# A change to a kernel

A Trainium2 kernel in Tile. Each change is traced through the code before it is run; then its result is given, and at the end why.

## The inputs

From the reference program:

~~~python
D_MODEL = 1024
BATCH = 1
SEQ = 256
DEPTH = 2
CHUNK = 64
LRU_WIDTH = D_MODEL // 2
LRU_BLOCKS = 8
LRU_BLOCK_DIM = LRU_WIDTH // LRU_BLOCKS
CONV_WIDTH = 4
LRU_C = 8.0
SB_HEADS = 8
SB_HEAD_DIM = (D_MODEL - LRU_WIDTH) // SB_HEADS
SB_WIDTH = SB_HEADS * SB_HEAD_DIM
MIX_WIDTH = LRU_WIDTH + SB_WIDTH
IN_WIDTH = 2 * LRU_WIDTH + 3 * SB_WIDTH
Q_BLOCK = 128
D_FF = 3 * D_MODEL
N_EXPERTS = 8
TOP_K = 2
EXPERT_BLOCK = 256
N_DENSE = (DEPTH + 1) // 2
N_MOE = DEPTH // 2
NORM_EPS = 1e-6
kernel_name = 'hymba_rglru_stickbreaking_moe_trunk'
_drawn_inputs = setup_inputs
def setup_inputs(seed: int = 0) -> dict:
    key = jax.random.key(seed)
    ks = jax.random.split(key, 24)
    f32 = jnp.float32
    nrm = lambda k, shp, sc: jax.random.normal(k, shp, f32) * sc
    a0 = jax.random.uniform(ks[9], (DEPTH, LRU_WIDTH), f32, 0.9, 0.999)
    sig = a0 ** (1.0 / LRU_C)
    lru_lambda = jnp.log(sig) - jnp.log1p(-sig)
    return {
        'x': nrm(ks[0], (BATCH, SEQ, D_MODEL), 1.0),
        'mix_norm': 1.0 + nrm(ks[1], (DEPTH, D_MODEL), 0.01),
        'w_in': nrm(ks[2], (DEPTH, D_MODEL, IN_WIDTH), D_MODEL ** -0.5),
        'conv_w': nrm(ks[3], (DEPTH, CONV_WIDTH, LRU_WIDTH), CONV_WIDTH ** -0.5),
        'conv_b': nrm(ks[4], (DEPTH, LRU_WIDTH), 0.01),
        'w_rgate': nrm(ks[5], (DEPTH, LRU_BLOCKS, LRU_BLOCK_DIM, LRU_BLOCK_DIM), LRU_BLOCK_DIM ** -0.5),
        'b_rgate': nrm(ks[6], (DEPTH, LRU_BLOCKS, LRU_BLOCK_DIM), 0.01),
        'w_igate': nrm(ks[7], (DEPTH, LRU_BLOCKS, LRU_BLOCK_DIM, LRU_BLOCK_DIM), LRU_BLOCK_DIM ** -0.5),
        'b_igate': nrm(ks[8], (DEPTH, LRU_BLOCKS, LRU_BLOCK_DIM), 0.01),
        'lru_lambda': lru_lambda,
        'lru_out_norm': 1.0 + nrm(ks[10], (DEPTH, LRU_WIDTH), 0.01),
        'sb_out_norm': 1.0 + nrm(ks[11], (DEPTH, SB_WIDTH), 0.01),
        'w_out': nrm(ks[12], (DEPTH, MIX_WIDTH, D_MODEL), MIX_WIDTH ** -0.5),
        'ffn_norm': 1.0 + nrm(ks[13], (DEPTH, D_MODEL), 0.01),
        'dense_w_gate': nrm(ks[14], (N_DENSE, D_MODEL, D_FF), D_MODEL ** -0.5),
        'dense_w_up': nrm(ks[15], (N_DENSE, D_MODEL, D_FF), D_MODEL ** -0.5),
        'dense_w_down': nrm(ks[16], (N_DENSE, D_FF, D_MODEL), D_FF ** -0.5),
        'router_w': nrm(ks[17], (N_MOE, D_MODEL, N_EXPERTS), D_MODEL ** -0.5),
        'moe_w_gate': nrm(ks[18], (N_MOE, N_EXPERTS, D_MODEL, D_FF), D_MODEL ** -0.5),
        'moe_w_up': nrm(ks[19], (N_MOE, N_EXPERTS, D_MODEL, D_FF), D_MODEL ** -0.5),
        'moe_w_down': nrm(ks[20], (N_MOE, N_EXPERTS, D_FF, D_MODEL), D_FF ** -0.5),
        'final_norm': 1.0 + nrm(ks[21], (D_MODEL,), 0.01),
    }
def setup_inputs(seed=0):
    import zlib
    import numpy as np
    out = dict(_drawn_inputs(seed))
    spreads = {}
    factors = {'mix_norm': 3.086,
     'b_rgate': 8.0,
     'b_igate': 8.0,
     'lru_out_norm': 6.894,
     'sb_out_norm': 7.732,
     'ffn_norm': 4.482,
     'final_norm': 5.49}
    for name, (base, spread) in spreads.items():
        noise = np.random.default_rng([zlib.crc32(name.encode()), seed]).standard_normal(out[name].shape)
        drawn = base * np.exp(spread * noise) if base else spread * noise
        out[name] = __import__('jax').numpy.asarray(drawn.astype(out[name].dtype))
    for name, factor in factors.items():
        out[name] = (out[name] * factor).astype(out[name].dtype)
    return out
~~~

## The kernel

This version passes the check below. Parts that the changes do not touch are left out, as marked.

~~~python
import math
import concourse.bass as bass
import concourse.tile as tile
from concourse import mybir
from concourse._compat import with_exitstack
F32 = mybir.dt.float32
F32R = mybir.dt.float32r
BF16 = mybir.dt.bfloat16
I32 = mybir.dt.int32
AF = mybir.ActivationFunctionType
OP = mybir.AluOpType
AX = mybir.AxisListType
PSUM = bass.MemoryType.PSUM
P = 128
D = 1024
KC = D // P
SEQ = 256
NB = SEQ // P
# ... lines 19 to 23 left out
FF = 3072
# ... lines 25 to 27 left out
E = 8
EPS = 1e-6
NEG = -1.0e30
RING = 8
# ... lines 32 to 34 left out
TILES = (3, 3, 3, 3, 3, 2, 2, 2)
PLACES = (0, 5, 1, 6, 2, 3, 7, 4)
FEW = TILES.index(2)
TT = max(TILES)
CAP = 32 * TT
QN = 4
QW = D // QN
ES = FF // D
@with_exitstack
def trunk(ctx, tc, x, mix_norm, w_in, conv_w, conv_b, w_rgate, b_rgate, w_igate, b_igate, lru_lambda,
# ... lines 45 to 47 left out
    ACT, DVE, POOL, PE = nc.scalar, nc.vector, nc.gpsimd, nc.tensor
    const = ctx.enter_context(tc.tile_pool(name="const", bufs=1))
    ring = ctx.enter_context(tc.tile_pool(name="ring", bufs=RING))
    wsp = tc.alloc_tile_pool(name="wsp", bufs=PIECES, side="right", reuse_waits="tile")
# ... lines 52 to 66 left out
    def slot_of_ring():
        pool = ring
        if more_ring:
            at = count[0] % (RING + sum(n for _, _, n in more_ring))
# ... lines 71 to 75 left out
    def load(blocks, between=None):
        t = slot_of_ring()
        at = 0
# ... lines 79 to 97 left out
    def piece(halves, i):
        r = halves[i // 2][:, i % 2 * 1024:(i % 2 + 1) * 1024]
        hi = wsp.tile([P, 1024], F32R, tag="whi", name="whi")
        lo = wsp.tile([P, 1024], F32R, tag="wlo", name="wlo")
        ACT.activation(hi, r, AF.Copy)
        DVE.tensor_tensor(lo, r, hi.bitcast(F32), op=OP.subtract)
        return hi, lo
    def piece_cols(halves, f):
        r = halves[f // 2].rearrange("p (k f) -> p k f", f=256)[:, :, f % 2 * P:(f % 2 + 1) * P]
        hi = wsp.tile([P, 1024], F32R, tag="whi", name="whi")
        lo = wsp.tile([P, 1024], F32R, tag="wlo", name="wlo")
# ... lines 109 to 113 left out
        PE.matmul(ps, sh, mh, start=start, stop=False)
        PE.matmul(ps, sh, ml, start=False, stop=False)
        PE.matmul(ps, sl, mh, start=False, stop=stop)
    tpool = tc.alloc_tile_pool(name="rows", bufs=1, side="right", reuse_waits="tile")
    setup = tc.alloc_tile_pool(name="setup", bufs=1, reuse_waits="tile")
    xs = [const.tile([P, D], F32, name=f"x{tb}") for tb in range(NB)]
# ... lines 120 to 136 left out
    row0, r0 = {}, 0
# ... lines 138 to 143 left out
    POOL.iota(jp, pattern=[[1, P]], base=0, channel_multiplier=-1)
    jq = setup.tile([P, P], I32, name="jq")
    POOL.iota(jq, pattern=[[1, P]], base=0, channel_multiplier=1)
    ident = const.tile([P, P], F32, name="ident")
    DVE.tensor_scalar(ident, jp, 0.0, None, op0=OP.is_equal)
# ... lines 149 to 162 left out
    DVE.tensor_scalar(identb, jp, 0.0, None, op0=OP.is_equal)
# ... lines 164 to 168 left out
    pt = bank_w("gt")
# ... lines 170 to 178 left out
    def vectors():
        pt = bank_w("vt")
# ... lines 181 to 186 left out
        DVE.tensor_tensor(ab, lam, neg, op=OP.min)
        DVE.tensor_scalar(neg, neg, 0.0, None, op0=OP.max)
        ACT.activation(ex, ab, AF.Exp)
        POOL.tensor_scalar(q, ex, 2.0, None, op0=OP.add)
        DVE.reciprocal(q, q)
        POOL.tensor_tensor(q, q, ex, op=OP.mult)
        POOL.tensor_tensor(q2, q, q, op=OP.mult)
# ... lines 194 to 197 left out
        POOL.tensor_tensor(acc, acc, q, op=OP.mult)
        POOL.tensor_scalar(acc, acc, 2.0, None, op0=OP.mult)
        POOL.tensor_tensor(acc, acc, neg, op=OP.add)
        POOL.tensor_scalar(spc, acc, 4.0, None, op0=OP.mult)
    def rstd_of(ss, n, name):
        r = const.tile([P, n], F32, tag="rstd", name=name, bufs=6)
        POOL.tensor_scalar(r, ss, EPS, None, op0=OP.add)
        POOL.tensor_tensor(r, r, half[:, :n], op=OP.pow)
        return r
    def rstd_of_halves(ss0, ss1):
        r = const.tile([P, 1], F32, tag="rstdf", name="rstdf", bufs=2)
        POOL.tensor_scalar(r, ss0, ss1, EPS, op0=OP.add, op1=OP.add)
        POOL.tensor_tensor(r, r, half[:, :1], op=OP.pow)
        return r
    def rstd_rows(tb, junk):
        ss = const.tile([P, 1], F32, tag="ss", name="ss", bufs=2)
        ACT.activation(junk, xs[tb], AF.Square, scale=1.0 / 32.0, accum_out=ss)
# ... lines 215 to 217 left out
        DVE.tensor_tensor(lo, src, hi.bitcast(F32), op=OP.subtract)
    def transposed(tb, hf, quarter=None):
        pt = bank_w("ht")
# ... lines 221 to 224 left out
    class Norm:
        def __init__(self, name, layer, pool):
            self.hi = pool.tile([P, KC, SEQ], F32R, tag="thi", name="hhi", bufs=2)
            self.lo = pool.tile([P, KC, SEQ], F32R, tag="tlo", name="hlo", bufs=2)
# ... lines 229 to 245 left out
    BLOCKS = [(tb, hf) for tb in range(NB) for hf in range(2)]
# ... lines 247 to 260 left out
    def mixer(layer, pool, norm, first, late):
        wi = w_in[layer]
        hhi, hlo, rs = norm.hi, norm.lo, norm.rs
# ... lines 264 to 272 left out
        for tb in range(NB):
            ps = bank_a("vps")
# ... lines 275 to 288 left out
        for tb in range(NB):
# ... lines 290 to 296 left out
        class Proj:
            def __init__(self, c0):
                self.raw = [load(b) for b in cols_by_half(wi, c0)]
            def chunk(self, f):
                hi, lo = piece_cols(self.raw, f)
# ... lines 302 to 314 left out
        def gates(c):
            ps = bank_w("gates")
# ... lines 317 to 337 left out
        yhi = norm.pool.tile([P, KC, SEQ], F32R, tag="thi", name="yhi", bufs=2)
        ylo = norm.pool.tile([P, KC, SEQ], F32R, tag="tlo", name="ylo", bufs=2)
# ... lines 340 to 363 left out
        def transposes(hd):
            pt = bank_w("wt")
# ... lines 366 to 373 left out
        def values(c):
            ps = bank_w("av")
# ... lines 376 to 381 left out
            ACT.activation(sq[:, c], ps[:, :SEQ], AF.Square, scale=inv)
            ACT.activation(yhi[:, CC + c], ps[:, :SEQ], AF.Copy, scale=gv)
            DVE.scalar_tensor_tensor(ylo[:, CC + c], ps[:, :SEQ], gv, yhi[:, CC + c].bitcast(F32),
                                     op0=OP.mult, op1=OP.subtract)
        sq = gi
        def stats(sq, name):
            pq = bank_w(name)
            for c in range(1, CC):
                POOL.tensor_tensor(sq[:, 0], sq[:, 0], sq[:, c], op=OP.add)
            for tb in range(NB):
                PE.matmul(pq[:, tb:tb + 1], sq[:, 0, tb * P:(tb + 1) * P], ones[:, 0:1], start=True, stop=True)
            ms = const.tile([P, NB], F32, tag="ms", name="ms", bufs=2)
            DVE.tensor_copy(ms, pq[:, :NB])
            return rstd_of(ms, NB, name)
        def lru_out(c, acc):
            g1, t = xp[:, c, 4:], th[:, c]
            DVE.tensor_tensor(g1, acc, rB, op=OP.mult)
            ACT.activation(t, g1, AF.Square)
            POOL.tensor_scalar(t, t, 0.044715, 1.0, op0=OP.mult, op1=OP.add)
            POOL.tensor_tensor(t, t, g1, op=OP.mult)
            ACT.activation(t, t, AF.Sigmoid, scale=2.0 * (2.0 / math.pi) ** 0.5)
            POOL.tensor_tensor(g1, g1, xc[:, c], op=OP.mult)
            DVE.tensor_tensor(g1, g1, t, op=OP.mult)
            gv = vec("gl", layer, c)
            ACT.activation(yhi[:, c], g1, AF.Copy, scale=gv)
            DVE.scalar_tensor_tensor(ylo[:, c], g1, gv, yhi[:, c].bitcast(F32), op0=OP.mult, op1=OP.subtract)
            ACT.activation(th[:, c], g1, AF.Square, scale=inv)
# ... lines 409 to 412 left out
        for c in range(CC):
            acc = pj.chunk(c)
            DVE.tensor_tensor(qT[:, c], acc[:, None, :].to_broadcast([P, 2, SEQ]), rM, op=OP.mult)
# ... lines 416 to 436 left out
        out_proj(1, out_pieces(layer, 1), yhi, ylo, r, None,
                 lambda tb: r.append(stats(gi, "rb") if tb == 0 else stats(th, "rl")))
        return yhi, ylo, r[1:]
# ... lines 440 to 442 left out
    def out_proj(grp, pcs, yhi, ylo, r, hook, before=None):
        def part(ps, tb, hf, i):
            k = grp * CC + i
            t = slice(tb * P, (tb + 1) * P)
            w = slice(hf * 512, (hf + 1) * 512)
            mm3(ps, yhi[:, k, t], ylo[:, k, t], pcs[i][0][:, w], pcs[i][1][:, w], i == 0, i == 3)
        def update(ps, tb, hf):
            w = slice(hf * 512, (hf + 1) * 512)
            DVE.scalar_tensor_tensor(xs[tb][:, w], ps, r[0][:, tb:tb + 1], xs[tb][:, w], op0=OP.mult, op1=OP.add)
        for tb in range(NB):
            for hfs in ((0, 1),) if hook is None or tb == 0 else ((0,), (1,)):
                pss = [bank_a("po") for _ in hfs]
                for i in range(4):
                    for hf, ps in zip(hfs, pss):
                        part(ps, tb, hf, i)
# ... lines 458 to 461 left out
                for hf, ps in zip(hfs, pss):
                    update(ps, tb, hf)
                    if hook:
                        hook(2 * tb + hf, 4)
    class Stream:
        def __init__(self, sources):
            self.sources, self.raw, self.n, self.ready = list(sources), [None, None], 0, []
        def take(self, n=1, ahead=PIECES - 2):
            if n == 1:
                ahead = min(ahead, max(2, (4 * len(self.sources) - self.n) // 4))
            while len(self.ready) < n + ahead and (self.n % 4 or self.n // 4 < len(self.sources)):
# ... lines 473 to 475 left out
                self.ready.append(piece(self.raw, self.n % 4))
# ... lines 477 to 481 left out
    def plan(jobs):
        yield "g", jobs[0], 0
        for at, job in enumerate(jobs):
            for s in range(NS):
# ... lines 486 to 490 left out
                elif at + 1 < len(jobs):
                    yield "g", jobs[at + 1], 0
                yield "last" if s + 1 == NS and at + 1 == len(jobs) else "d", job, s
    def ffn_slabs(jobs):
        for name, job, s in plan(jobs):
            if name in "gu":
                yield cols(job.wg if name == "g" else job.wu, s * FS)
            else:
                yield rows_by_half(job.wd, s * FS) if name == "last" and job.nt == 1 else rows(job.wd, s * FS)
    class Rows:
        def __init__(self, nt, wg, wu, wd, scales=None):
            self.nt, self.wg, self.wu, self.wd, self.scales = nt, wg, wu, wd, scales
    def swiglu(pool, jobs, extra, stream=None):
        pending = []
        def hooks(name, job, s, i):
            if (name == "g" or name == "d" and s == NS - 2 and job is jobs[-1]) and i == 1 and pending:
                turned.append(turn(*pending.pop(), name == "d"))
            extra(name, job, s, i)
        stream = stream or Stream(ffn_slabs(jobs))
        def up(job, s, name):
            ps = [bank_w(name) for _ in range(job.nt)]
            def part(i, n, p):
                for j in range(2):
                    k = i * 2 + j
                    t = slice(n * P, (n + 1) * P)
                    c = slice(j * 512, (j + 1) * 512)
                    mm3(ps[n], job.hi[:, k, t], job.lo[:, k, t], p[0][:, c], p[1][:, c], k == 0, k == KC - 1)
            if s == 0 and name == "g" and job.nt > 1:
                pcs = stream.take(4, PIECES - 4)
                for n in range(job.nt):
                    for i in range(4):
                        part(i, n, pcs[i])
                        hooks("first", job, n, i)
            else:
                for i in range(4):
# ... lines 526 to 528 left out
                    hooks(name, job, s, i)
            return ps
        def gate(job, s):
            acts = []
            for n, p in enumerate(up(job, s, "g")):
                a = pool.tile([P, FS], F32, tag="act", name="act", bufs=job.nt)
                ACT.activation(a, p, AF.Silu, scale=job.scales[n] if job.scales else 1.0)
                acts.append(a)
            return acts
        def turn(job, acts, spare):
            nt = job.nt
            if nt == 1 and spare:
                t = pool.tile([P, KC, P], F32R, tag="ehi", name="ahl", bufs=1)
# ... lines 542 to 545 left out
            for n in range(nt):
                pt = bank_w("at")
                for f in range(FC):
                    PE.transpose(pt[:, f * P:(f + 1) * P], acts[n][:, f * P:(f + 1) * P], ident)
                t = slice(n * P, (n + 1) * P)
                split_out(ahi[:, :, t], alo[:, :, t], pt.rearrange("p (k t) -> p k t", k=FC))
            return ahi, alo
        def down(job, s, last, ahi, alo):
# ... lines 554 to 556 left out
            def part(f, n, hf, p, q):
                t = slice(n * P, (n + 1) * P)
                c = slice(q * 512, (q + 1) * 512)
                mm3(job.accs[n][hf], ahi[:, f, t], alo[:, f, t], p[0][:, c], p[1][:, c],
                    s == 0 and f == 0, s == NS - 1 and f == FC - 1)
            if last and nt > 1:
                pcs = stream.take(4, PIECES - 4)
                for n in range(nt):
                    for hfs in ((0,), (1,)) if n else ((0, 1),):
                        for f in range(FC):
                            for hf in hfs:
                                part(f, n, hf, pcs[f], hf)
                                hooks("last", job, 2 * n + hf, f)
                        for hf in hfs:
                            hooks("last", job, 2 * n + hf, FC)
            elif last:
                for i in range(4):
# ... lines 574 to 576 left out
                    hooks("last", job, s, i)
            else:
                for f in range(FC):
# ... lines 580 to 583 left out
                    hooks("d", job, s, f)
        def times(job, acts, ups):
            for a, b, q in zip(acts, ups, range(job.nt)):
                if job.scales:
                    DVE.scalar_tensor_tensor(a, b, job.scales[q], a, op0=OP.mult, op1=OP.mult)
                else:
                    DVE.tensor_tensor(a, a, b, op=OP.mult)
        turned = []
        for name, job, s in plan(jobs):
            if name == "g":
                acts = gate(job, s)
            elif name == "u":
                times(job, acts, up(job, s, "u"))
                pending.append((job, acts))
            else:
                down(job, s, name == "last", *turned.pop(0))
    def dense(job, pool, stream, late, hook):
        def hooks(name, job, s, i):
            if name == "first" and s == 0 and i == 0:
                late()
            if name == "first" and s + 1 == NB and i == 3:
# ... lines 605 to 607 left out
            if name == "last":
                if i == FC:
                    tb, hf = BLOCKS[s]
                    w = slice(hf * 512, (hf + 1) * 512)
                    DVE.tensor_tensor(xs[tb][:, w], xs[tb][:, w], job.accs[tb][hf], op=OP.add)
                hook(s, i)
        swiglu(pool, [job], hooks, stream)
    class Route:
        def __init__(self, j, layer, pool, tpool, grow):
            self.grow, self.g, self.pool = grow, (lambda k: vec("ffn", layer, k)), pool
            scratch = tpool.tile([P, 2, CC, P], F32, tag="bd", name="scratch").rearrange("p a b c -> p (a b c)")
            square = lambda i: scratch[:, i * E * E:(i + 1) * E * E].rearrange("p (a b) -> p a b", b=E)
            self.rw, self.tie = (square(i) for i in range(2))
            self.cmp = scratch[:, 2 * E * E:4 * E * E].rearrange("p (s a b) -> p s a b", s=2, b=E)
            self.lT = [scratch[:E, 512 + tb * P:512 + (tb + 1) * P] for tb in range(NB)]
            POOL.dma_start(self.rw, router_w[j].rearrange("(k p) e -> p k e", p=P))
            POOL.iota(self.tie, pattern=[[-1, E], [1, E]], base=0, channel_multiplier=0,
# ... lines 625 to 632 left out
            self.hb = [pool.tile([P, 3, D], BF16, name="hb", bufs=2) for _ in range(NB)]
            self.hT = tpool.tile([P, NB, KC, P], F32, tag="thi", name="hT", bufs=2)
            self.h = tpool.tile([P, NB, D], F32, tag="tlo", name="hrow", bufs=2)
            self.ss = [const.tile([P, 4], F32, tag="ssf", name="ssf", bufs=2) for _ in range(NB)]
            self.rs, self.pl = [], []
# ... lines 638 to 640 left out
            POOL.iota(self.slot, pattern=[[1, P]], base=0, channel_multiplier=0, allow_small_or_imprecise_dtypes=True)
            self.pos = pool.tile([P, NB, E], F32, name="pos", bufs=1)
            self.steps = [pool.tile([P, E, E], F32, name=f"step{i}", bufs=1) for i in range(3)]
            for t, pattern in zip(self.steps, ([[1, E], [0, E]], [[0, E], [1, E]], [[-1, E], [1, E]])):
                POOL.iota(t, pattern=pattern, base=0, channel_multiplier=0, allow_small_or_imprecise_dtypes=True)
            DVE.tensor_scalar(self.steps[2], self.steps[2], 0.0, None, op0=OP.is_lt)
        def turn(self, tb, hf, quick=False):
            banks = [transposed(tb, hf, h) for h in (0, 1)] if quick else [transposed(tb, hf)]
            for n, chunks in enumerate(banks):
                for k, chunk in chunks:
                    if n:
                        DVE.tensor_scalar(self.hT[:, tb, k], chunk, self.g(k), None, op0=OP.mult)
                    else:
                        ACT.activation(self.hT[:, tb, k], chunk, AF.Copy, scale=self.g(k))
        def square(self, tb, hf):
            w = slice(hf * 512, (hf + 1) * 512)
            ACT.activation(self.hb[tb][:, 2, w], xs[tb][:, w], AF.Square, scale=1.0 / 32.0,
                           accum_out=self.ss[tb][:, hf:hf + 1])
            if hf:
                self.rs.append(rstd_of_halves(self.ss[tb][:, 0:1], self.ss[tb][:, 1:2]))
        def row(self, tb, lo, hi):
            for hf in range(lo // 512, (hi - 1) // 512 + 1):
                a, b = max(lo, hf * 512), min(hi, hf * 512 + 512)
                DVE.scalar_tensor_tensor(self.h[:, tb, a:b], xs[tb][:, a:b], self.rs[tb],
                                         self.grow[hf][:, a - hf * 512:b - hf * 512], op0=OP.mult, op1=OP.mult)
        def part(self, i, tb, lo, hi):
            ACT.activation(self.hb[tb][:, i, lo:hi], self.h[:, tb, lo:hi], AF.Copy)
        def left(self, i, tb, lo, hi):
            h = self.h[:, tb, lo:hi]
            DVE.tensor_tensor(h, h, self.hb[tb][:, i, lo:hi], op=OP.subtract)
        def logits(self, tb):
            pl = bank_w("logit")
            for k in range(KC):
                PE.matmul(pl[:E, :P], self.rw[:, k], self.hT[:, tb, k], start=(k == 0), stop=(k == KC - 1))
            DVE.tensor_copy(self.lT[tb], pl[:E, :P])
            self.pl.append(pl)
        def choose(self, tb, between=()):
            pl, lg, between = self.pl[tb], self.lg[:, tb], iter(between)
            PE.transpose(pl[:, SEQ:SEQ + E], self.lT[tb], ident[:E, :E])
            next(between, lambda: None)()
            DVE.tensor_copy(lg, pl[:, SEQ:SEQ + E])
            next(between, lambda: None)()
            cmp, rank = self.cmp, self.rank[:, tb]
            lj = lg[:, None, :].to_broadcast([P, E, E])
            le = lg[:, :, None].to_broadcast([P, E, E])
# ... lines 686 to 689 left out
            DVE.tensor_reduce(rank, cmp.rearrange("p s a b -> p a s b"), axis=AX.XY, op=OP.add)
# ... lines 691 to 693 left out
        def places(self):
            pos, selb = self.pos, self.selb
            pp = bank_w("pos")
            PE.matmul(pp[:, 0:E], self.tri, selb[:, 0], start=True, stop=True)
            PE.matmul(pp[:, E:2 * E], self.tri, selb[:, 1], start=True, stop=False)
            PE.matmul(pp[:, E:2 * E], self.onesb, selb[:, 0], start=False, stop=True)
            DVE.scalar_tensor_tensor(pos.rearrange("p b e -> p (b e)"), pp[:, :2 * E], 1.0,
                                     self.sel.rearrange("p b e -> p (b e)"), op0=OP.add, op1=OP.mult)
            DVE.tensor_scalar(pos, pos, -1.0, None, op0=OP.add)
        def one_hot(self, pos, e, n=TILES[0]):
            oh = self.pool.tile([P, NB, CAP], BF16, name="oh", bufs=2)[:, :, :32 * n]
            for tb in range(NB):
                DVE.tensor_scalar(oh[:, tb], self.slot[:, :32 * n], pos[:, tb, e:e + 1], None, op0=OP.is_equal)
            return oh
        def hook(self, n, i):
            if (n, i) == (0, 4):
                self.square(0, 0)
            if (n, i) == (1, 4):
                self.square(0, 1)
            if (n, i) == (2, 1):
                self.turn(0, 0)
            if (n, i) == (2, 2):
                self.turn(0, 1)
            if (n, i) == (2, 3):
                self.row(0, 0, D)
            if (n, i) == (2, 4):
                self.part(0, 0, 0, 512)
                self.part(0, 0, 512, D)
                self.square(1, 0)
            if (n, i) == (3, 0):
                self.logits(0)
                self.left(0, 0, 0, 512)
                self.left(0, 0, 512, D)
            if (n, i) == (3, 1):
                self.choose(0)
                self.part(1, 0, 0, D)
            if (n, i) == (3, 2):
                self.turn(1, 0)
        def late(self):
# ... lines 733 to 739 left out
            self.square(1, 1)
            self.left(1, 0, 0, D)
            self.turn(1, 1, True)
            self.part(2, 0, 0, D)
# ... lines 744 to 751 left out
            self.oh = self.one_hot(self.pos, 0)
            left(1, 2)
            left(1, 3)
    def moe(j, pool, psum, route):
        lg, sel, selb, hb, rs, pos = route.lg, route.sel, route.selb, route.hb, route.rs, route.pos
# ... lines 757 to 763 left out
        count, key, rank, limit, number = (small(n, (E,)) for n in ("count", "key", "rank", "limit", "number"))
        place, picked = small("place", (E, E)), small("picked", (E, E))
        both = small("both", (2, E, E))
        numberi = pool.tile([P, E], I32, name="numberi", bufs=1)
        spos, sgate = small("spos", (NB, E)), small("sgate", (NB, E))
        row, column, before = route.steps
        def pick(to, of):
            DVE.tensor_tensor(picked, place, of, op=OP.mult)
            DVE.tensor_reduce(to, picked, axis=AX.X, op=OP.add)
        def places():
            pc = bank("w", "count")
            PE.matmul(pc[:, :E], onesb, selb[:, 0], start=True, stop=False)
            PE.matmul(pc[:, :E], onesb, selb[:, 1], start=False, stop=True)
            DVE.tensor_copy(count, pc[:, :E])
            DVE.tensor_copy(key, count)
            DVE.tensor_scalar(key[:, 0:1], count[:, 0:1], float(2 * SEQ), None, op0=OP.add)
            other = key[:, None, :].to_broadcast([P, E, E])
            own = key[:, :, None].to_broadcast([P, E, E])
# ... lines 782 to 784 left out
            DVE.tensor_reduce(rank, both.rearrange("p s a b -> p a s b"), axis=AX.XY, op=OP.add)
            DVE.tensor_tensor(place, rank[:, None, :].to_broadcast([P, E, E]), row, op=OP.is_equal)
            pick(number, column)
            DVE.tensor_copy(numberi, number)
            for tb in range(NB):
                pick(spos[:, tb], pos[:, tb, None, :].to_broadcast([P, E, E]))
            DVE.tensor_scalar(limit, rank, FEW - 0.5, 32.0, op0=OP.is_gt, op1=OP.mult)
            DVE.tensor_scalar(limit, limit, -1.0, float(CAP), op0=OP.mult, op1=OP.add)
            DVE.tensor_tensor(key, count, limit, op=OP.subtract)
            DVE.tensor_reduce(most, key, axis=AX.X, op=OP.max)
            DVE.tensor_scalar(most, most, 0.0, None, op0=OP.max)
            DVE.tensor_copy(mosti, most)
        def gates():
            for tb in range(NB):
                DVE.tensor_scalar(lg[:, tb], lg[:, tb], rs[tb], None, op0=OP.mult)
            DVE.tensor_reduce(nmax, lg, axis=AX.X, op=OP.max)
            DVE.tensor_scalar(nmax, nmax, -1.0, None, op0=OP.mult)
            for tb in range(NB):
                ACT.activation(gate[:, tb], lg[:, tb], AF.Exp, bias=nmax[:, tb:tb + 1])
            DVE.tensor_tensor(gate, gate, sel, op=OP.mult)
            DVE.tensor_reduce(den, gate, axis=AX.X, op=OP.add)
            DVE.reciprocal(den, den)
            for tb in range(NB):
                DVE.tensor_scalar(gate[:, tb], gate[:, tb], den[:, tb:tb + 1], None, op0=OP.mult)
            for tb in range(NB):
                pick(sgate[:, tb], gate[:, tb, None, :].to_broadcast([P, E, E]))
        def bank(tag, name, shape=(P, 512), dtype=F32):
            return psum.tile(list(shape), dtype, tag=tag, name=name, bufs=2)
        def lots(tag, name, tiles):
            banks = [bank(tag, name) for _ in range((tiles + 1) // 2)]
            return banks, [banks[t // 2][:, t % 2 * QW:(t % 2 + 1) * QW] for t in range(tiles)]
        def tiles_of(banks, tiles):
            for n, b in enumerate(banks):
                w = min(2, tiles - 2 * n) * QW
                yield b[:, :w], slice(2 * n * QW, 2 * n * QW + w)
        class Expert:
            def __init__(self, n, weights, pos, gate, e):
                self.n, self.weights, self.pos, self.scales, self.e = n, weights, pos, gate, e
                self.banks, self.acts, self.turned = {}, {}, {}
            def source(self, name, s):
                if callable(self.weights):
                    self.weights = self.weights()
                w = self.weights["gud".index(name)]
# ... lines 828 to 853 stand in the diff
                for b, at in tiles_of(self.banks["g"][0], self.n):
                    ACT.activation(a[:, at], b, AF.Silu)
                self.acts[s] = a
            def times(self, s):
                a = self.acts[s]
                for b, at in tiles_of(self.banks["u"][0], self.n):
                    DVE.tensor_tensor(a[:, at], a[:, at], b, op=OP.mult)
            def turn(self, s):
                a = self.acts.pop(s)
                aT = pool.tile([P, TT, 2, QN, 32], F32, name="aT", bufs=2)
                flat = aT.rearrange("p t c q n -> p (t c q n)")
                n = 2 * self.n
                for b in range((n + 3) // 4):
                    m = min(4, n - 4 * b)
                    pt = bank("w", "at")
                    for x in range(m):
                        y = 4 * b + x
                        PE.transpose(pt[:, x * P:(x + 1) * P], a[:, y * P:(y + 1) * P], ident)
                    to = flat[:, 4 * b * P:(4 * b + m) * P]
                    if b % 2:
                        DVE.tensor_copy(to, pt[:, :m * P])
                    else:
                        ACT.activation(to, pt[:, :m * P], AF.Copy)
                self.turned[s] = aT
            def one_hot(self):
                self.oh = route.one_hot(self.pos, self.e, self.n)
            def gather(self, kq):
                c32 = 32 * self.n
                if kq == 0:
                    self.xT = pool.tile([P, KC * CAP], F32, name="xT", bufs=2)[:, :KC * c32].rearrange(
                        "p (k t) -> p k t", k=KC)
                pt = bank("w", "gat")
                for k in range(4):
                    n = 0
                    for tb in range(NB):
                        for i in range(3):
                            c = (kq * 4 + k) * P
                            PE.matmul(pt[:, k * c32:(k + 1) * c32], hb[tb][:, i, c:c + P], self.oh[:, tb],
                                      start=(n == 0), stop=(n == 5))
                            n += 1
                to = self.xT[:, kq * 4:kq * 4 + 4].rearrange("p k t -> p (k t)")
                if kq:
                    DVE.tensor_copy(to, pt[:, :4 * c32])
                else:
                    ACT.activation(to, pt[:, :4 * c32], AF.Copy)
            def turn_one_hot(self, exact=False):
                self.exact, kind, c32 = exact, F32 if exact else F32R, 32 * self.n
                self.ohT = pool.tile([CAP, NB, P], kind, tag="ohT", name="ohTx" if exact else "ohT", bufs=1)[:c32]
                pt = bank("w", "oht", (CAP, NB, P), BF16)[:c32]
                for tb in range(NB):
# ... lines 904 to 913 stand in the diff
                    ps, to = self.banks["d"][1][t][q * 32:(q + 1) * 32], slice(t * 32, (t + 1) * 32)
                    if self.exact:
                        if (q + t) % 2:
                            DVE.tensor_copy(self.y[to, w], ps)
                        else:
                            ACT.activation(self.y[to, w], ps, AF.Copy)
                    else:
                        ACT.activation(self.yhi[to, w], ps, AF.Copy)
                        DVE.tensor_tensor(self.ylo[to, w], ps, self.yhi[to, w].bitcast(F32), op=OP.subtract)
            def scatter(self, tb, lo, hi):
                w, ps = slice(lo, hi), bank("w", "sc")[:, :hi - lo]
                if self.exact:
                    PE.matmul(ps, self.ohT[:, tb], self.y[:, w], start=True, stop=True)
                else:
                    PE.matmul(ps, self.ohT[:, tb], self.yhi[:, w], start=True, stop=False)
# ... lines 929 to 958 stand in the diff
                for s in range(ES):
                    if s + 1 < ES:
                        yield "u", job, s
                        yield "g", job, s + 1
                        if s + 2 == ES:
                            yield "u", job, s + 1
                    elif at + 1 < len(jobs):
# ... lines 966 to 972 stand in the diff
                if i == 1 and waiting and (name == "g" or name == "d" and s == ES - 2 and after is None):
                    done, n = waiting.pop(0)
                    done.turn(n)
                if name == "u" and s == ES - 1:
# ... lines 977 to 983 stand in the diff
                    places()
                if name == "u" and s == 0 and i == 0 and at == 0 and whole:
# ... lines 986 to 999 stand in the diff
                    job.times(s)
                    waiting.append((job, s))
                elif s == ES - 1 and job is not jobs[-1]:
# ... lines 1003 to 1018 stand in the diff
        def in_place(r):
            return lambda: weights(nc.values_load(numberi[0:1, r:r + 1], engines=(mybir.EngineType.SP,),
                                                  min_val=0, max_val=E - 1))
        jobs = [Expert(TILES[r], in_place(r) if r else [w[j, 0] for w in every], spos, sgate, r) for r in PLACES]
        jobs[0].oh = route.oh
        jobs[0].gather(0)
        jobs[0].gather(1)
        run(jobs, True)
# ... lines 1027 to 1033 stand in the diff
                        DVE.tensor_tensor(pos[:, tb], pos[:, tb], limit, op=OP.subtract)
                with tc.For_i(0, E) as e:
                    job = Expert(TT, weights(e), pos, gate, 0)
                    job.one_hot()
                    for kq in range(2):
                        job.gather(kq)
                    run([job], False)
                    DVE.tensor_scalar(pos[:, :, :1], pos[:, :, :1], -float(CAP), None, op0=OP.add)
                    for to in (pos, gate):
# ... lines 1043 to 1053 stand in the diff
        for tb in range(NB):
            for hf in range(2):
                norm.block(tb, hf)()
            first += [piece(first_slab, 2 * tb + i) for i in range(2)]
        for tb in range(NB):
            norm.stat(tb)
    vectors()
    load_gates(0)
    setup.release()
    first_pieces, late = lambda: first, lambda: None
    for layer in range(DEPTH):
        if layer % 2:
            grow = g_rows(ffn_norm[layer])
        with tc.tile_pool(name=f"mix{layer}", bufs=1, reuse_waits="tile") as pool:
            y = mixer(layer, pool, norm, first_pieces, late)
        if layer % 2:
            extra = tc.alloc_tile_pool(name="ringx", bufs=RING_MOE, reuse_waits="tile")
        with tc.tile_pool(name=f"ffn{layer}", bufs=1, reuse_waits="tile") as pool:
            if layer % 2 == 0:
                j = layer // 2
                norm = Norm("ffn", layer, tpool)
                job = Rows(NB, dense_w_gate[j], dense_w_up[j], dense_w_down[j], norm.rs)
                job.hi, job.lo = norm.hi, norm.lo
                stream = Stream(ffn_slabs([job]))
                hook, late = norm_hooks(norm, stream.start)
                pcs = out_pieces(layer, 0)
                order_as_written(True)
                out_proj(0, pcs, *y, hook)
                norm = Norm("mix", layer + 1, tpool)
                stream_v = Stream([cols(w_in[layer + 1], 4 * LW)])
                hook, late_v = norm_hooks(norm, stream_v.start)
                dense(job, pool, stream, late, hook)
                first_pieces, late = (lambda: stream_v.take(4)), late_v
            else:
                j = layer // 2
                route = Route(j, layer, pool, tpool, grow)
# ... lines 1090 to 1096 left out
                with (tc.tile_pool(name="ringy", bufs=RING_MOE2, reuse_waits="tile") as extra2,
                      tc.tile_pool(name="moe", bufs=1, reuse_waits="tile") as mpool,
                      tc.tile_pool(name="psumx", bufs=2, space=PSUM, reuse_waits="tile") as mpsum):
# ... lines 1100 to 1107 left out
_OUT = (1, SEQ, D)
# ... lines 1109 to 1123 left out
~~~

## The check

Each version is built for the chip and then run in the instruction-level simulator with its race detector on. The run must end, and the outputs must be finite and agree with the reference within bounds. A version can fail by a data race, a semaphore race, a deadlock, NaN or inf, wrong values, a read of memory that it has not written, or a refusal by the build. The simulator fills memory that was never written with NaN and refuses most reads of bytes that still belong to an earlier tile. Tile gives a tile its slot at its first write; tiles of one tag take their slots in the order in which the code first writes them, while other ready work may be reordered; a deadlock over slots is found when the kernel is built.

## Change 1, to the kernel above

~~~diff
--- before.py
+++ after.py
@@ -828,26 +828,26 @@
                 if name == "d":
                     return w[s * D:(s + 1) * D, :].rearrange("(k p) f -> p k f", p=P)
                 return w[:, s * D:(s + 1) * D].rearrange("(k p) f -> p k f", p=P)
-            def product(self, name, s, hooks):
+            def product(self, name, s, hooks, by_tile=False):
                 if name != "d" or s == 0:
                     self.banks[name] = lots(name, name, self.n)
                 outs = self.banks[name][1]
                 for i in range(4):
                     w = load([self.source(name, s)[:, 2 * i:2 * i + 2]])
-                    for kk in range(2):
+                    steps = [(kk, t) for kk in range(2) for t in range(self.n)]
+                    for kk, t in sorted(steps, key=lambda step: step[1]) if by_tile and i == 3 else steps:
                         k = 2 * i + kk
                         first = k == 0 and (name != "d" or s == 0)
                         last = k == KC - 1 and (name != "d" or s == ES - 1)
-                        for t in range(self.n):
-                            if name == "d":
-                                sh = self.turned[s][:, t, kk, i]
-                            else:
-                                sh = self.xT[:, k, t * 32:(t + 1) * 32]
-                            for q in range(QN):
-                                PE.matmul(outs[t][q * 32:(q + 1) * 32], sh,
-                                          w[:, kk * D + q * QW:kk * D + (q + 1) * QW],
-                                          start=first and t % 2 == 0,
-                                          stop=last and (t % 2 == 1 or t == self.n - 1))
+                        if name == "d":
+                            sh = self.turned[s][:, t, kk, i]
+                        else:
+                            sh = self.xT[:, k, t * 32:(t + 1) * 32]
+                        for q in range(QN):
+                            PE.matmul(outs[t][q * 32:(q + 1) * 32], sh,
+                                      w[:, kk * D + q * QW:kk * D + (q + 1) * QW],
+                                      start=first and t % 2 == 0,
+                                      stop=last and (t % 2 == 1 or t == self.n - 1))
                     hooks(name, self, s, i)
             def gate(self, s):
                 a = pool.tile([P, TT * QW], F32, name="act", bufs=2)
@@ -904,10 +904,10 @@
                     PE.transpose(pt[:, tb], self.oh[:, tb], identb)
                 DVE.tensor_copy(self.ohT, pt)
                 if exact:
-                    self.y = pool.tile([CAP, D], F32, tag="yhi", name="yx", bufs=1)[:c32]
+                    self.y = pool.tile([P, D], F32, tag="yhi", name="yx", bufs=1)[:c32]
                 else:
-                    self.yhi = pool.tile([CAP, D], F32R, tag="yhi", name="yhi", bufs=1)[:c32]
-                    self.ylo = pool.tile([CAP, D], F32R, name="ylo", bufs=1)[:c32]
+                    self.yhi = pool.tile([P, D], F32R, tag="yhi", name="yhi", bufs=1)[:c32]
+                    self.ylo = pool.tile([P, D], F32R, tag="ylo", name="ylo", bufs=1)[:c32]
             def rows(self, q):
                 w = slice(q * QW, (q + 1) * QW)
                 for t in range(self.n):
@@ -929,30 +929,92 @@
                     PE.matmul(ps, self.ohT[:, tb], self.ylo[:, w], start=False, stop=True)
                 DVE.scalar_tensor_tensor(xs[tb][:, w], ps, self.scales[:, tb, self.e:self.e + 1], xs[tb][:, w],
                                          op0=OP.mult, op1=OP.add)
-        THIRDS = ((0, 512), (512, 768), (768, 1024))
+            def spread(self):
+                og = pool.tile([P, D], F32, tag="ylo", name="og", bufs=1)[:, :NB * self.n * P]
+                og = og.rearrange("p (b t q n) -> p b t q n", b=NB, t=self.n, q=QN)
+                self.ohT = pool.tile([P, KC * CAP], F32, tag="xT", name="ogT", bufs=2)
+                for tb in range(NB):
+                    oh = self.oh[:, tb].rearrange("p (t n) -> p t n", n=32)
+                    DVE.tensor_scalar(og[:, tb], oh[:, :, None, :].to_broadcast([P, self.n, QN, 32]),
+                                      self.scales[:, tb, self.e:self.e + 1], None, op0=OP.mult)
+                for tb in range(NB):
+                    pt = bank("w", "ogt")
+                    for t in range(self.n):
+                        PE.transpose(pt[:, t * P:(t + 1) * P], og[:, tb, t].rearrange("p q n -> p (q n)"), ident)
+                    to = self.ohT[:, tb * TT * P:(tb * TT + self.n) * P]
+                    if tb:
+                        DVE.tensor_copy(to, pt[:, :self.n * P])
+                    else:
+                        ACT.activation(to, pt[:, :self.n * P], AF.Copy)
         class Final:
             def __init__(self):
                 self.grow = g_rows(final_norm)
                 ys = slot_of_ring()
                 self.ys = [ys[:, tb * D:(tb + 1) * D] for tb in range(NB)]
                 self.ss = [const.tile([P, 4], F32, tag="ssf", name="ssf", bufs=2) for _ in range(NB)]
-            def square(self, n, tb):
-                lo, hi = THIRDS[n]
-                ss, x, y = self.ss[tb], xs[tb], self.ys[tb]
-                ACT.activation(y[:, 512:512 + hi - lo], x[:, lo:hi], AF.Square, scale=1.0 / 32.0,
-                               accum_out=ss[:, n:n + 1])
+            def carry(self, n):
                 if n == 0:
-                    POOL.tensor_tensor(y[:, :512], x[:, :512], self.grow[0], op=OP.mult)
-                if n == 1:
-                    POOL.tensor_tensor(ss[:, 0:1], ss[:, 0:1], ss[:, 1:2], op=OP.add)
-            def finish(self):
-                rs = [rstd_of_halves(ss[:, 0:1], ss[:, 2:3]) for ss in self.ss]
+                    self.banks = [bank(tag, "xf") for tag in "gguu"]
+                tb, hf = BLOCKS[n]
+                PE.matmul(self.banks[n], ident, xs[tb][:, hf * 512:(hf + 1) * 512], start=True, stop=False)
+            def scatter(self, job):
+                y = pool.tile([P, D], F32, tag="yhi", name="yl", bufs=1)
+                for t in range(job.n):
+                    to, ps = y[:, t * QW:(t + 1) * QW], job.banks["d"][1][t]
+                    if t % 2:
+                        DVE.tensor_copy(to, ps)
+                    else:
+                        ACT.activation(to, ps, AF.Copy)
+                for t in range(job.n):
+                    for turn in range(2):
+                        for q in (0, 2, 1, 3):
+                            tb = (q + turn) % 2
+                            lot, at = slice(q * 32, (q + 1) * 32), (tb * TT + t) * P
+                            PE.matmul(self.banks[2 * tb + q // 2][:, q % 2 * QW:(q % 2 + 1) * QW],
+                                      job.ohT[lot, at:at + P], y[lot, t * QW:(t + 1) * QW],
+                                      start=False, stop=t == job.n - 1 and turn == 1)
+            def store(self, tb, hf, y, engine):
+                w = slice(hf * 512, (hf + 1) * 512)
+                engine.dma_start(out[0, tb * P:(tb + 1) * P, w], y)
+            def of_banks(self):
+                banks, ss = self.banks, self.ss
+                y = [[self.ys[tb][:, hf * 512:(hf + 1) * 512] for hf in range(2)] for tb in range(NB)]
+                bn = const.tile([P, 16], F32, name="bn")
+                for hf in range(2):
+                    ACT.activation(y[0][hf], banks[hf], AF.Square, scale=1.0 / 32.0, accum_out=ss[0][:, hf:hf + 1])
+                for hf in range(2):
+                    DVE.bn_stats(bn[:, hf * 6:(hf + 1) * 6], banks[2 + hf])
+                DVE.bn_aggr(bn[:, 12:14], bn[:, :12])
+                DVE.scalar_tensor_tensor(ss[1][:, 0:1], bn[:, 12:13], bn[:, 12:13], bn[:, 13:14],
+                                         op0=OP.mult, op1=OP.add)
+                r1 = rstd_of(ss[1][:, 0:1], 1, "rs")
+                r0 = rstd_of_halves(ss[0][:, 0:1], ss[0][:, 1:2])
+                DVE.tensor_tensor(y[0][0], banks[0], self.grow[0], op=OP.mult)
+                for hf in range(2):
+                    DVE.scalar_tensor_tensor(y[1][hf], banks[2 + hf], r1, self.grow[hf], op0=OP.mult, op1=OP.mult)
+                    self.store(1, hf, y[1][hf], nc.sync)
+                ACT.activation(y[0][0], y[0][0], AF.Copy, scale=r0)
+                self.store(0, 0, y[0][0], ACT)
+                DVE.scalar_tensor_tensor(y[0][1], banks[1], r0, self.grow[1], op0=OP.mult, op1=OP.mult)
+                self.store(0, 1, y[0][1], ACT)
+                for n, (tb, hf) in enumerate(BLOCKS):
+                    w = slice(hf * 512, (hf + 1) * 512)
+                    if tb:
+                        DVE.tensor_copy(xs[tb][:, w], banks[n])
+                    else:
+                        ACT.activation(xs[tb][:, w], banks[n], AF.Copy)
+            def of_rows(self):
                 for tb in range(NB):
-                    y0, y1 = self.ys[tb][:, :512], self.ys[tb][:, 512:]
-                    ACT.activation(y0, y0, AF.Copy, scale=rs[tb])
-                    DVE.scalar_tensor_tensor(y1, xs[tb][:, 512:], rs[tb], self.grow[1], op0=OP.mult, op1=OP.mult)
-                    nc.sync.dma_start(out[0, tb * P:(tb + 1) * P, :512], y0)
-                    nc.sync.dma_start(out[0, tb * P:(tb + 1) * P, 512:], y1)
+                    for hf in range(2):
+                        w = slice(hf * 512, (hf + 1) * 512)
+                        ACT.activation(self.ys[tb][:, w], xs[tb][:, w], AF.Square, scale=1.0 / 32.0,
+                                       accum_out=self.ss[tb][:, hf:hf + 1])
+                    r = rstd_of_halves(self.ss[tb][:, 0:1], self.ss[tb][:, 1:2])
+                    for hf in range(2):
+                        w = slice(hf * 512, (hf + 1) * 512)
+                        DVE.scalar_tensor_tensor(self.ys[tb][:, w], xs[tb][:, w], r, self.grow[hf],
+                                                 op0=OP.mult, op1=OP.mult)
+                        self.store(tb, hf, self.ys[tb][:, w], nc.sync)
         def order(jobs):
             yield "g", jobs[0], 0
             for at, job in enumerate(jobs):
@@ -966,7 +1028,7 @@
                         yield "g", jobs[at + 1], 0
                     yield "d", job, s
         def run(jobs, whole):
-            waiting = []
+            waiting, finals = [], []
             def hooks(name, job, s, i):
                 at = jobs.index(job)
                 after = jobs[at + 1] if at + 1 < len(jobs) else None
@@ -977,7 +1039,12 @@
                     if i == 0 and after:
                         after.one_hot()
                     if i == 2:
-                        job.turn_one_hot(after is None)
+                        if whole and after is None:
+                            job.spread()
+                        else:
+                            job.turn_one_hot(after is None)
+                if name == "d" and s == ES - 1 and after is None and whole:
+                    finals[0].carry(i)
                 if name == "d" and s == ES - 2 and after and i in (1, 2):
                     after.gather(i - 1)
                 if name == "g" and s == 0 and i == 0 and at == 0 and whole:
@@ -986,14 +1053,14 @@
                     gates()
                 if name == "u" and s == 0 and at > 0:
                     jobs[at - 1].scatter(i // 2, i % 2 * 512, i % 2 * 512 + 512)
-            final = None
             for name, job, s in order(jobs):
-                if name == "d" and s == ES - 1 and job is jobs[-1] and whole:
-                    final = Final()
+                closing = name == "d" and s == ES - 1 and job is jobs[-1] and whole
+                if closing:
+                    finals.append(Final())
                 if name == "d" and s not in job.turned:
                     done, n = waiting.pop(0)
                     done.turn(n)
-                job.product(name, s, hooks)
+                job.product(name, s, hooks, closing)
                 if name == "g":
                     job.gate(s)
                 elif name == "u":
@@ -1003,16 +1070,15 @@
                     for q in range(QN):
                         job.rows(q)
             job = jobs[-1]
-            for n, (lo, hi) in enumerate(THIRDS):
-                for q in range(lo // QW, hi // QW):
+            if whole:
+                finals[0].scatter(job)
+                finals[0].of_banks()
+            else:
+                for q in range(QN):
                     job.rows(q)
                 for tb in range(NB):
-                    job.scatter(tb, lo, hi)
-                if whole:
-                    for tb in range(NB):
-                        final.square(n, tb)
-            if whole:
-                final.finish()
+                    for hf in range(2):
+                        job.scatter(tb, hf * 512, hf * 512 + 512)
         every = (moe_w_gate, moe_w_up, moe_w_down)
         def weights(e):
             return [w[j][bass.ds(e, 1)].rearrange("o d f -> (o d) f") for w in every]
@@ -1027,7 +1093,7 @@
         order_as_written(False)
         shift = pool.tile([P, NB, E], F32, name="shift", bufs=1)
         n_most = nc.values_load(mosti[0:1, 0:1], min_val=0, max_val=SEQ)
-        for taken in range(0, SEQ - 32 * min(TILES), CAP):
+        def others(taken):
             with tc.If(n_most > taken):
                 if not taken:
                     for tb in range(NB):
@@ -1043,11 +1109,11 @@
                         DVE.tensor_copy(shift, to)
                         DVE.tensor_copy(to[:, :, :E - 1], shift[:, :, 1:])
                         DVE.tensor_copy(to[:, :, E - 1:], shift[:, :, :1])
-                final = Final()
-                for n in range(3):
-                    for tb in range(NB):
-                        final.square(n, tb)
-                final.finish()
+                if taken + CAP < SEQ - 32 * min(TILES):
+                    others(taken + CAP)
+                if not taken:
+                    Final().of_rows()
+        others(0)
     norm = Norm("mix", 0, tpool)
     first = []
     with tc.manual_schedule(engines={mybir.EngineType.DVE, mybir.EngineType.Activation}):
~~~

### Trace

1. The hunks, in order.
- `product` gains `by_tile`; for `i == 3` the (kk, t) steps are sorted by tile. It touches banks of tags "g", "u", "d".
- `turn_one_hot`: `yx`, `yhi`, `ylo` grow from [CAP, D] to [P, D]; `ylo` gets an explicit tag.
- New `spread`: `og` (tag "ylo"), `ogT` (tag "xT", bufs 2), PSUM tag "w".
- `Final`: `carry` takes four banks with tags g, g, u, u; `scatter` uses `yl` (tag "yhi"); `of_banks` adds `bn`, the stores and copies to `xs`; `of_rows` is new.
- `run`: hooks call `spread` and `carry`; the `THIRDS` tail is replaced.
- The overflow loop becomes nested `tc.If` blocks, with `of_rows` at the end of the outermost.

2. `by_tile`. The last job has r = PLACES[-1] = 4, so n = TILES[4] = 3. At i = 3 the order is (0,0), (1,0), (0,1), (1,1), (0,2), (1,2). Here s = ES-1 = 2, so `first` is false throughout. `last` needs k = 7, kk = 1: stop falls on (1,1) and (1,2), the final writes of bank 0 (tiles 0, 1) and bank 1 (tile 2). For every other call `steps` reproduces the old kk-outer order.

3. `spread`, space and writers. `og` uses NB·n·P = 768 of 1024 columns, and the split b·t·q·n = 2·3·4·32 = 768 agrees. Both tb halves are written from `oh` and `self.scales`, which is `sgate`, written by `gates()` during job 0. `pt` takes 384 of 512 columns. `to` covers columns 0..384 for tb 0 and 384..768 for tb 1, and KC·CAP = 768. Row q·32+n of the block (tb, t) holds the gated one-hot of slot t·32+n over the tokens. Widening to P partitions leaves bytes per partition at 4 KiB.

4. Slots. Can tag "ylo" or "yhi" (bufs 1) block? The previous job's `scatter` runs at `name == "u" and s == 0` of this job, before `spread` at "u", s = 2, i = 2, so both slots are free. Tag "xT": the last job's `xT` holds one slot and the previous job's `xT` was last read in its own u, s = 2 product; with `after` None no further gather follows, and `ogT` takes that slot. For the last job `order` yields g0, u0, g1, d0, u1, g2, u2, d1, d2. The last readers of g and u banks are `gate(2)` and `times(2)`, both before d2, where `carry(0)` asks for two g and two u slots. `turn(2)` fires at `name == "d" and s == ES - 2 and after is None`. No wait here points forward.

5. `carry`. Hooks i = 0..3 of d2 each issue `PE.matmul(self.banks[n], ident, xs[tb][...], start=True, stop=False)`: fp32, K = 128, M = 128, N = 512, one whole bank. The Trainium skill, "PSUM — Partial Sum Buffer", states that any matmul write sets the bits of its columns on the quadrants it writes, so all four banks end with every bit set and later `start=False` matmuls add. The last write of `xs` before this was job 6's scatter, earlier in the code.

6. `Final.scatter`, values. `y[:, t*QW:(t+1)*QW]` is written for t = 0..2 on all 128 partitions; partition q·32+n holds slot n, output quarter q. The matmul contracts over `lot` (K = 32) and writes bank 2·tb + q//2, columns (q%2)·256. Each pair (tb, q) occurs once per t over the two turns, so the sum equals the old `scatter`. The two PSUM readers, ACT on tile 0 and DVE on tile 1, share a d bank; Tile serialises two engines on one bank of a tensor.

7. `Final.scatter`, row tiles against banks. `lot` starts at partition 32·q, so each q is a different row tile, and each output spans all four quadrants. For t = 0:
- turn 0: q0 → tb 0, bank 0; q2 → bank 1; q1 → tb 1, bank 2; q3 → bank 3.
- turn 1: q0 → tb 1, bank 2; q2 → bank 3; q1 → tb 0, bank 0; q3 → bank 1.
- t = 1, turn 0 repeats: q0 bank 0, q2 bank 1, q1 bank 2, q3 bank 3; t = 2 likewise.
Within a turn the four row tiles hit four banks. Across turns they do not: bank 2 is written by row tile 32 and, two instructions later, by row tile 0; bank 3 by row tile 96, then row tile 64; bank 0 by row tile 32 in turn 1, then row tile 0 at the next t.

8. Does anything order those pairs? The Trainium skill, "TensorE: Matmul & The Clock Gate", states that matmuls start and end in program order, but that different row tiles run concurrently with starts about 4 ns apart. Take turn 0's q1 (bank 2) and turn 1's q0 (bank 2). The second needs row tile 0, held by turn 0's q0, which was issued two instructions before q1. Its weight load into those rows adds a gap, yet no instruction makes it wait for q1's end: q3 lies between them on a third row tile. The columns differ (256..512 against 0..256), so no data dependency links them. Tile gives two TensorE instructions queue order only, and both write the same PSUM tile `self.banks[2]`. The skill's PSUM page states that writes from different row tiles of one tiling mode into one bank and quadrant collide and that software must synchronise them. The printed code has no semaphore, manual edge or full-array matmul between the turns. The pair is an unordered bank conflict, and it recurs at each of the five turn boundaries.

9. The stop flags. At t = 2, turn 1, the four matmuls reach banks 2, 3, 0, 1, each the last write of its bank, so each group closes once.

10. `of_banks`. `bn[:, 0:12]` is written by two `bn_stats` calls before `bn_aggr` fills 12:14; mean² + variance is the mean square over 1024 columns, matching the scale (1/32)². `ss[1][:, 0:1]` and `ss[0][:, 0:2]` are written before their reads. Each DVE instruction has at most one PSUM tensor input. `y[0][hf]` first takes the squares as junk and is then overwritten. The copies to `xs` fill all four blocks for the overflow path.

11. `others`. SEQ − 32·2 = 192 gives taken = 0 and 96, as the old range did; 96 + 96 < 192 is false and ends the recursion. `of_rows` runs after the inner block and rewrites `out` from `xs`. Lines 1100 to 1107 are left out.

12. Weighing. Shapes, slots, first writes and sums close. The fault that stands is step 8: matmuls of different row tiles write one PSUM tile with only queue order between them. It lies on the main path and is reached on every run, before `of_banks`. The forecast is a PSUM bank conflict in `Final.scatter`, first on `self.banks[2]` between turn 0's q = 1 and turn 1's q = 0; the rotation that keeps each turn on four banks leaves room for a pass only if reuse of a row tile counts as an order for its neighbours.

Verdict before the run: it fails with a data race (chance of passing: 42 in 100).

### Result

The version failed with a data race.

~~~text
PsumBankConflict: PSUM bank conflict (core 0): PE WRITE(xf_11873) and the earlier PE WRITE(xf_11873) both use PSUM bank 5, partitions 0-31, and nothing orders them: the earlier instruction is PE instruction #9305 and engine PE is only synchronized with PE instructions through #9293. PSUM collision: two Tensor Engine matmuls from different row tiles (stationary operands at SBUF partitions 32 and 0, tiling mode 32x128) write the same PSUM bank quadrant (partitions 0-127 and 0-127) without ordering. The PE array runs different row tiles of one tiling mode concurrently; on trn2 this is NRT error 1004 (PSUM_COLLISION) at 4 or more fp32 columns per matmul and silently wrong sums at 1-2 columns.
Prior Instruction I-11963 :  PE Matmult out=[dt.float32@xf_11873_set+256:[[512, 128], [1, 256]]] in=[dt.float32@yl_11957_set+32768:[[1024, 32], [1, 256]], dt.float32@ogT_11684_set+24960:[[768, 32], [1, 128]]] start_tensor_calc=False stop_tensor_calc=False tile_size=(32, 128) tile_position=(32, 0) 
Current Instruction I-11965 :  PE Matmult out=[dt.float32@xf_11873_set:[[512, 128], [1, 256]]] in=[dt.float32@yl_11957_set:[[1024, 32], [1, 256]], dt.float32@ogT_11684_set+384:[[768, 32], [1, 128]]] start_tensor_calc=False stop_tensor_calc=False tile_size=(32, 128) tile_position=(0, 0) 
~~~

## Trying a fix

Step 8 found it: I-11963 is turn 0's q = 1 (row tile 32), I-11965 turn 1's q = 0 (row tile 0), both into `self.banks[2]`. Giving each row tile its own bank removes every such pair, without needing an order.

~~~diff
--- before.py
+++ after.py
@@ -956,6 +956,7 @@
                 if n == 0:
                     self.banks = [bank(tag, "xf") for tag in "gguu"]
-                tb, hf = BLOCKS[n]
-                PE.matmul(self.banks[n], ident, xs[tb][:, hf * 512:(hf + 1) * 512], start=True, stop=False)
+                for tb in range(NB):
+                    PE.matmul(self.banks[n][:, tb * QW:(tb + 1) * QW], ident, xs[tb][:, n * QW:(n + 1) * QW],
+                              start=tb == 0, stop=False)
             def scatter(self, job):
                 y = pool.tile([P, D], F32, tag="yhi", name="yl", bufs=1)
@@ -967,41 +968,45 @@
                         ACT.activation(to, ps, AF.Copy)
                 for t in range(job.n):
-                    for turn in range(2):
-                        for q in (0, 2, 1, 3):
-                            tb = (q + turn) % 2
+                    for tb in range(NB):
+                        for q in range(QN):
                             lot, at = slice(q * 32, (q + 1) * 32), (tb * TT + t) * P
-                            PE.matmul(self.banks[2 * tb + q // 2][:, q % 2 * QW:(q % 2 + 1) * QW],
+                            PE.matmul(self.banks[q][:, tb * QW:(tb + 1) * QW],
                                       job.ohT[lot, at:at + P], y[lot, t * QW:(t + 1) * QW],
-                                      start=False, stop=t == job.n - 1 and turn == 1)
+                                      start=False, stop=t == job.n - 1 and tb == NB - 1)
             def store(self, tb, hf, y, engine):
                 w = slice(hf * 512, (hf + 1) * 512)
                 engine.dma_start(out[0, tb * P:(tb + 1) * P, w], y)
             def of_banks(self):
-                banks, ss = self.banks, self.ss
+                ss, bn = self.ss, self.ys[1]
                 y = [[self.ys[tb][:, hf * 512:(hf + 1) * 512] for hf in range(2)] for tb in range(NB)]
-                bn = const.tile([P, 16], F32, name="bn")
-                for hf in range(2):
-                    ACT.activation(y[0][hf], banks[hf], AF.Square, scale=1.0 / 32.0, accum_out=ss[0][:, hf:hf + 1])
-                for hf in range(2):
-                    DVE.bn_stats(bn[:, hf * 6:(hf + 1) * 6], banks[2 + hf])
-                DVE.bn_aggr(bn[:, 12:14], bn[:, :12])
-                DVE.scalar_tensor_tensor(ss[1][:, 0:1], bn[:, 12:13], bn[:, 12:13], bn[:, 13:14],
+                cut = [slice(q * QW, (q + 1) * QW) for q in range(QN)]
+                part = [[b[:, tb * QW:(tb + 1) * QW] for b in self.banks] for tb in range(NB)]
+                g = [self.grow[q // 2][:, q % 2 * QW:(q % 2 + 1) * QW] for q in range(QN)]
+                for q in range(QN):
+                    ACT.activation(self.ys[0][:, cut[q]], part[0][q], AF.Square, scale=1.0 / 32.0,
+                                   accum_out=ss[0][:, q:q + 1])
+                for q in range(QN):
+                    DVE.bn_stats(bn[:, q * 6:(q + 1) * 6], part[1][q])
+                DVE.bn_aggr(bn[:, 24:26], bn[:, :24])
+                DVE.scalar_tensor_tensor(ss[1][:, 0:1], bn[:, 24:25], bn[:, 24:25], bn[:, 25:26],
                                          op0=OP.mult, op1=OP.add)
+                POOL.tensor_tensor(ss[0][:, 0:2], ss[0][:, 0:2], ss[0][:, 2:4], op=OP.add)
                 r1 = rstd_of(ss[1][:, 0:1], 1, "rs")
                 r0 = rstd_of_halves(ss[0][:, 0:1], ss[0][:, 1:2])
-                DVE.tensor_tensor(y[0][0], banks[0], self.grow[0], op=OP.mult)
+                for q in range(2):
+                    DVE.tensor_tensor(self.ys[0][:, cut[q]], part[0][q], g[q], op=OP.mult)
                 for hf in range(2):
-                    DVE.scalar_tensor_tensor(y[1][hf], banks[2 + hf], r1, self.grow[hf], op0=OP.mult, op1=OP.mult)
+                    for q in (2 * hf, 2 * hf + 1):
+                        DVE.scalar_tensor_tensor(self.ys[1][:, cut[q]], part[1][q], r1, g[q],
+                                                 op0=OP.mult, op1=OP.mult)
                     self.store(1, hf, y[1][hf], nc.sync)
                 ACT.activation(y[0][0], y[0][0], AF.Copy, scale=r0)
                 self.store(0, 0, y[0][0], ACT)
-                DVE.scalar_tensor_tensor(y[0][1], banks[1], r0, self.grow[1], op0=OP.mult, op1=OP.mult)
+                for q in (2, 3):
+                    DVE.scalar_tensor_tensor(self.ys[0][:, cut[q]], part[0][q], r0, g[q], op0=OP.mult, op1=OP.mult)
                 self.store(0, 1, y[0][1], ACT)
-                for n, (tb, hf) in enumerate(BLOCKS):
-                    w = slice(hf * 512, (hf + 1) * 512)
-                    if tb:
-                        DVE.tensor_copy(xs[tb][:, w], banks[n])
-                    else:
-                        ACT.activation(xs[tb][:, w], banks[n], AF.Copy)
+                for q in range(QN):
+                    ACT.activation(xs[0][:, cut[q]], part[0][q], AF.Copy)
+                    DVE.tensor_copy(xs[1][:, cut[q]], part[1][q])
             def of_rows(self):
                 for tb in range(NB):
~~~

Bank q now holds quarter q for both token blocks, so only row tile 32·q adds to it. One start clears the bank; the second carry overwrites cleared columns, as `product` already does. Four statistics groups fill 24 columns of `ys[1]`, read before the output overwrites them, so no tile grows. ACT and DVE now share all four banks and Tile must serialise them. The remaining risk is `of_banks`, whose statistics the stopped run left unproven. Chance of passing: 80 in 100.

The patched version passed the check.

The run confirms that the conflict is gone and that the 24-column statistics in `of_banks` pass; the patched version was not run on a chip. It cures the fault by layout, with no order added between row tiles. It gives up the separate banks per token block: ACT and DVE now share every bank of `of_banks`, where Tile serialises them. No hunk was tested alone.

## Why change 1 failed

The rule comes from the Trainium skill, "PSUM — Partial Sum Buffer": different row tiles of one tiling mode may not write one bank and quadrant unsynchronised, and disjoint columns do not help. Before the change, every scatter matmul took its stationary operand from partition 0, so one row tile did all the writing.

A chip would be exposed too: that page gives error 1004 at 4 or more fp32 columns when such writes overlap, and these have 256 (not run on a chip).

The trace in hindsight. The forecast was right. Step 8 decided it, from the bank table of step 7. Step 4's order stands on recount: `s + 2 == ES` holds at s = 1, which gives g0, u0, g1, d0, u1, g2, u2, d1, d2. The result settles step 12's doubt: reuse of row tile 0 gives no order against row tile 32. Step 4's claim on tag "xT" rested on the default tag matching, and step 10's `bn_stats` semantics were assumed; the first run stopped before `of_banks`. The patched version keeps both the tag and the formula, with four groups in place of two, and passed.

To carry over. When matmuls that use only some row groups of the array take their stationary operands from different start partitions, list row tile against PSUM bank and quadrant over the whole loop, across loop trips as well as within one. Two row tiles of one tiling mode that write the same bank and quadrant with only queue order between them conflict, even on disjoint columns.
